# A change to a kernel

A Trainium2 kernel in raw Bass. Each change is traced through the code before it is run; then its result is given, and at the end why.

## The inputs

From the reference program:

~~~python
D_MODEL = 1024
BATCH = 1
SEQ = 512
DEPTH = 2
MLA_HEADS = 4
MLA_Q_RANK = 256
MLA_KV_RANK = 128
MLA_NOPE = 64
MLA_ROPE = 32
MLA_V = 64
MLA_Q_BLOCK = 128
SC_WIDTH = 256
SC_KERNEL = 3
CF_WIDTH = 256
CF_KERNEL = 31
GQ_HEADS = 4
GQ_KV_HEADS = 2
GQ_HEAD_DIM = 64
WINDOW = 128
BLOCK = 128
ROPE_THETA = 10000.0
N_EXPERTS = 16
EXPERT_FF = 1024
EC_CAPACITY_FACTOR = 2
LN_EPS = 1e-5
RMS_EPS = 1e-6
DEEPNORM_ALPHA = (2 * DEPTH) ** 0.25
DEEPNORM_BETA = (8 * DEPTH) ** -0.25
NEG_INF = -1e30
IN_SPLITS = (MLA_Q_RANK, MLA_KV_RANK, MLA_ROPE,
             SC_WIDTH, SC_WIDTH, SC_WIDTH,
             CF_WIDTH, CF_WIDTH,
             GQ_HEADS * GQ_HEAD_DIM, GQ_KV_HEADS * GQ_HEAD_DIM, GQ_KV_HEADS * GQ_HEAD_DIM)
D_IN = sum(IN_SPLITS)
D_MIX = MLA_HEADS * MLA_V + SC_WIDTH + CF_WIDTH + GQ_HEADS * GQ_HEAD_DIM
kernel_name = "hybrid_parallel_mla_conv_swa_ecmoe_encoder"
_drawn_inputs = setup_inputs
def setup_inputs(seed: int = 0) -> dict:
    key = jax.random.key(seed)
    ks = jax.random.split(key, 24)
    L = DEPTH
    x = jax.random.normal(ks[0], (BATCH, SEQ, D_MODEL), jnp.float32)
    offset = jax.random.randint(ks[1], (BATCH, 1), 0, 1024, dtype=jnp.int32)
    positions = (offset + jnp.arange(SEQ, dtype=jnp.int32)[None, :]).astype(jnp.int32)
    return {
        "x": x,
        "positions": positions,
        "w_in": _normal(ks[2], (L, D_MODEL, D_IN), D_MODEL ** -0.5),
        "q_norm_g": 1.0 + _normal(ks[3], (L, MLA_Q_RANK), 0.02),
        "w_uq": _normal(ks[4], (L, MLA_Q_RANK, MLA_HEADS * (MLA_NOPE + MLA_ROPE)), MLA_Q_RANK ** -0.5),
        "kv_norm_g": 1.0 + _normal(ks[5], (L, MLA_KV_RANK), 0.02),
        "w_ukv": _normal(ks[6], (L, MLA_KV_RANK, MLA_HEADS * (MLA_NOPE + MLA_V)), MLA_KV_RANK ** -0.5),
        "sconv_w": _normal(ks[7], (L, SC_KERNEL, SC_WIDTH), SC_KERNEL ** -0.5),
        "cconv_w": _normal(ks[8], (L, CF_KERNEL, CF_WIDTH), CF_KERNEL ** -0.5),
        "cconv_b": _normal(ks[9], (L, CF_WIDTH), 0.02),
        "cnorm_g": 1.0 + _normal(ks[10], (L, CF_WIDTH), 0.02),
        "cnorm_b": _normal(ks[11], (L, CF_WIDTH), 0.02),
        "sink": _normal(ks[12], (L, GQ_HEADS), 0.5),
        "w_out": _normal(ks[13], (L, D_MIX, D_MODEL), DEEPNORM_BETA * D_MIX ** -0.5),
        "ln1_g": 1.0 + _normal(ks[14], (L, D_MODEL), 0.02),
        "ln1_b": _normal(ks[15], (L, D_MODEL), 0.02),
        "w_router": _normal(ks[16], (L, D_MODEL, N_EXPERTS), D_MODEL ** -0.5),
        "b_router": _normal(ks[17], (L, N_EXPERTS), 0.01),
        "w_gate": _normal(ks[18], (L, N_EXPERTS, D_MODEL, EXPERT_FF), D_MODEL ** -0.5),
        "w_up": _normal(ks[19], (L, N_EXPERTS, D_MODEL, EXPERT_FF), D_MODEL ** -0.5),
        "w_down": _normal(ks[20], (L, N_EXPERTS, EXPERT_FF, D_MODEL), DEEPNORM_BETA * EXPERT_FF ** -0.5),
        "ln2_g": 1.0 + _normal(ks[21], (L, D_MODEL), 0.02),
        "ln2_b": _normal(ks[22], (L, D_MODEL), 0.02),
    }
def setup_inputs(seed=0):
    import zlib
    import numpy as np
    out = dict(_drawn_inputs(seed))
    spreads = {}
    factors = {'q_norm_g': 8.0,
     'kv_norm_g': 8.0,
     'cconv_b': 8.0,
     'cnorm_g': 8.0,
     'cnorm_b': 8.0,
     'sink': 29.314,
     'b_router': 8.0}
    for name, (base, spread) in spreads.items():
        noise = np.random.default_rng([zlib.crc32(name.encode()), seed]).standard_normal(out[name].shape)
        drawn = base * np.exp(spread * noise) if base else spread * noise
        out[name] = __import__('jax').numpy.asarray(drawn.astype(out[name].dtype))
    for name, factor in factors.items():
        out[name] = (out[name] * factor).astype(out[name].dtype)
    return out
~~~

## The kernel

This version passes the check below. Parts that the changes do not touch are left out, as marked.

~~~python
from contextlib import ExitStack
import concourse.bass as bass
import numpy as np
from concourse import mybir
F32 = mybir.dt.float32
F32R = mybir.dt.float32r
I32 = mybir.dt.int32
I16 = mybir.dt.int16
U32 = mybir.dt.uint32
ALU = mybir.AluOpType
ACT = mybir.ActivationFunctionType
AX_X = mybir.AxisListType.X
P = 128
DEPTH, D, S = 2, 1024, 512
KD = D // P
NT = S // P
MLA_H, NOPE, ROPE, VD = 4, 64, 32, 64
QK = NOPE + ROPE
Q_RANK, KV_RANK = 256, 128
GQ_H, GQ_D = 4, 64
SC_K, CF_K, CF_W = 3, 31, 256
N_EXP, FF, CAP = 16, 1024, 64
PAIRS = N_EXP // 2
LN_EPS, RMS_EPS = 1e-5, 1e-6
ALPHA = (2 * DEPTH) ** 0.25
MLA_SCALE = float(QK) ** -0.5
GQ_SCALE = float(GQ_D) ** -0.5
CF_G, CF_A, SC_C, SC_H, SC_B, KV, GQK, QLAT, GQQ, GQV, KROPE = 0, 2, 4, 6, 8, 10, 11, 12, 14, 16, 17
N_IN = 18
IN_SLOTS = N_IN // 2
RING = 16
SLOT = 2 * FF
HI_AT = IN_SLOTS
X_HI_AT = HI_AT + 2
WOUT_AT = X_HI_AT + 2
LN1_AT = WOUT_AT + D // P // 2
MOE_AT = LN1_AT + 1
PAIR_CHUNKS = 3 * KD
LN2_AT = MOE_AT + PAIRS * PAIR_CHUNKS
CHUNKS = -(-(LN2_AT + 1) // RING) * RING
BODY_PAIRS = 2
assert BODY_PAIRS * PAIR_CHUNKS % RING == 0
def loads(slot, last):
    return sum(n % RING == slot and not HI_AT <= n < WOUT_AT for n in range(min(last, LN2_AT) + 1))
PAR = {}
_at = 0
for _name, _n in (("sconv", 2 * SC_K), ("cconv", 2 * CF_K), ("cconv_b", 2), ("cnorm_g", 2), ("cnorm_b", 2),
                  ("q_g", 2), ("kv_g", 1), ("sink", GQ_H), ("b_router", N_EXP)):
    PAR[_name] = _at
    _at += _n
N_PAR = _at
IDENT, ONES, ROT_A, ROT_D, BAND, FREQ = 0, P, 2 * P, 3 * P, 4 * P, 4 * P + 3 * P
N_CONST = FREQ + 1
TWO_PI_1 = 6.28125
TWO_PI_2 = float(np.float32(np.floor((2 * np.pi - TWO_PI_1) * 2**20) / 2**20))
TWO_PI_3 = float(np.float32(2 * np.pi - TWO_PI_1 - TWO_PI_2))
ROUND = 1.5 * 2.0**23
PI_BELOW = 3.1415925
TILE_ORDER = (0, 2, 1, 3)
def bank_uses():
    order = []
    for place, t in enumerate(TILE_ORDER):
        for half in range(2):
            order.append((("xT", t, half), 4 + (2 * place + half) % 4))
    for i in range(N_IN):
        order.append((("in", i), i % 4))
        if i == QLAT + 1:
            order += [(("ssq", 0), 4), (("mean",), 6), (("rotD", 0), 7)]
        if i == GQQ + 1:
            order += [(("ssq", 1), 5)]
        if i == GQV:
            order += [(("rotD", 1), 4), (("rotD", 2), 6)]
    order += [(("var",), 7), (("gvT",), 5)]
    order += [(("qup", h), 4 + h) for h in range(MLA_H)]
    order += [(("kup", 0), 4), (("kup", 1), 5), (("vup", 0), 6), (("vup", 1), 7)]
    order += [(("rotQ",), 6), (("rotK",), 2)]
    order += [(("YD", 0), 5), (("YD", 1), 6)]
    for i in range(NT * GQ_H):
        order += [(("SD", i), (0, 1, 4, 7)[i % 4]), (("TD", i), 2 + i % 2)]
    order += [(("YA", 0), 4), (("YA", 1), 7)]
    for i in range(NT * MLA_H):
        order += [(("SA", i), (0, 1, 5, 6)[i % 4]), (("TA", i), 2 + i % 2)]
    for t in range(NT):
        order += [(("mix", t, n), (2 * t + n) % 4) for n in range(2)]
        order += [(("x1T", t, half), 4 + half) for half in range(2)]
    order += [(("logits",), 6), (("affT",), 7), (("slotT",), 6)]
    place, count = {}, [0] * 8
    for name, bank in order:
        place[name] = (bank, count[bank])
        count[bank] += 1
    first = list(count)
    pair = [(("xsT", half), 6 + half) for half in range(2)]
    pair += [(("G", n), n) for n in range(2)] + [(("U", n), 2 + n) for n in range(2)]
    pair += [(("hT", half), 6 + half) for half in range(2)]
    pair += [(("O", n), 4 + n) for n in range(2)]
    pair += [(("Y", t, n), 6 + n) for t in range(NT) for n in range(2)]
    for name, bank in pair:
        place[name] = (bank, count[bank])
        count[bank] += 1
    per_pair = [c - f for c, f in zip(count, first)]
    total = [f + PAIRS * q for f, q in zip(first, per_pair)]
    return place, per_pair, total
USES, PER_PAIR, PER_LAYER = bank_uses()
def trunk(nc, x_in, positions, w_in, w_uq, w_ukv, w_router, params, w_out, ln1, ln2, w_gate, w_up, w_down,
          consts, iota, out):
    x1_rows = nc.dram_tensor("x1_rows", (S, D), F32, kind="Internal").ap()
    with ExitStack() as ctx:
        def sb(name, shape, dt=F32):
            return ctx.enter_context(nc.sbuf_tensor(name, shape, dt))
        def sem(name):
            return ctx.enter_context(nc.semaphore(name))
        with nc.sbuf_tensor("w_lo", [P, IN_SLOTS, SLOT], F32R) as w_lo, \
                nc.sbuf_tensor("w_hi", [P, 2, SLOT], F32R) as w_hi, \
                nc.sbuf_tensor("x_hi", [P, KD, S], F32R) as x_hi:
# ... lines 115 to 119 left out
        par = sb("par", [P, N_PAR])
        wq = sb("wq", [P, 2, MLA_H * QK])
        wkv = sb("wkv", [P, MLA_H * (NOPE + VD)])
        wr = sb("wr", [P, KD, N_EXP])
        X = sb("X", [P, NT, D])
        with nc.sbuf_tensor("x_low", [P, KD, S], F32R) as x_lo:
# ... lines 126 to 136 left out
        def view(flat, at, *shape):
            n = int(np.prod(shape))
            v = flat[:, at:at + n]
            if len(shape) == 2:
                v = v.rearrange("p (a b) -> p a b", b=shape[1])
            return v
# ... lines 143 to 149 left out
        pt_a = view(Xf, 0, 4, S)
        pt_d = view(Xf, 0, GQ_H, 3 * P)
        p_d = view(Xf, 2048, GQ_H, 3 * P)
        p_a = view(Xf, 2048, 4, S)
        tmp_d = view(Xf, 2048, 3, S)
        Qh = view(work, 0, MLA_H, S)
        Kh = view(work, 2048, MLA_H, S)
        mix = view(work, 4096, 8, S)
        YA, YB, YC, YD = 0, 2, 4, 6
        qlat = view(work, 8192, 2, S)
        V = view(work, 8192, NT, MLA_H * VD)
# ... lines 161 to 171 left out
        G = view(work, 10240, S)
# ... lines 173 to 186 left out
        slot_f = stat[:, 160:168]
        slot_gate = stat[:, 168:176]
        c_rms, c_ln = stat[:, 176:177], stat[:, 177:178]
        aff = view(work, 7168 + 384, NT, N_EXP)
        banks = [ctx.enter_context(nc.psum_tensor(f"bank{i}", [P, 512], F32)) for i in range(8)]
        slot_full = [sem(f"slot_full{i}") for i in range(RING)]
        chunk_free = sem("chunk_free")
        bank_full = [sem(f"bank_full{i}") for i in range(8)]
        bank_free = [sem(f"bank_free{i}") for i in range(8)]
        consts_in, x_in_sem, pos_in = sem("consts_in"), sem("x_in_sem"), sem("pos_in")
        params_in = sem("params_in")
        x_hi_ready, w_hi_ready, w_lo0_ready, w_lo_ready = (
            sem(n) for n in ("x_hi_ready", "w_hi_ready", "w_lo0_ready", "w_lo_ready"))
        small_ready = sem("small_ready")
        x_ready, x_stored, x_back = sem("x_ready"), sem("x_stored"), sem("x_back")
        angles_ready, sines_ready, trig_ready = sem("angles_ready"), sem("sines_ready"), sem("trig_ready")
        prod_ready, sconv_ready, yb_ready = sem("prod_ready"), sem("sconv_ready"), sem("yb_ready")
        cconv_ready, cdev_ready, csq_ready = sem("cconv_ready"), sem("cdev_ready"), sem("csq_ready")
        rnorm_ready, lat_ready, z_ready, th_ready, yc_ready = (
            sem(n) for n in ("rnorm_ready", "lat_ready", "z_ready", "th_ready", "yc_ready"))
        rot_d_out, rope_d_ready = sem("rot_d_out"), sem("rope_d_ready")
        cos_a_done, rope_a_ready = sem("cos_a_done"), sem("rope_a_ready")
        dmax_ready, dexp_done, dp_ready, pvd_done = (
            sem(n) for n in ("dmax_ready", "dexp_done", "dp_ready", "pvd_done"))
        amax_ready, ap_ready, pva_done = sem("amax_ready"), sem("ap_ready"), sem("pva_done")
        var_ready, rstd_ready = sem("var_ready"), sem("rstd_ready")
        x1_ready, x1_stored, y_init = sem("x1_ready"), sem("x1_stored"), sem("y_init")
        nmr_ready, centred, gained, biased = (sem(n) for n in ("nmr_ready", "centred", "gained", "biased"))
        lsub_ready, lexp_done, aff_ready, slots_ready, route_ready = (
            sem(n) for n in ("lsub_ready", "lexp_done", "aff_ready", "slots_ready", "route_ready"))
        cur_ready = sem("cur_ready")
        xs_full = [sem(f"xs_full{i}") for i in range(2)]
        g_ready = sem("g_ready")
        dve_step, act_step, pool_step = sem("dve_step"), sem("act_step"), sem("pool_step")
        passed = {e: sem(f"passed_{e}") for e in ("dve", "act", "pool", "pe")}
        def at(lay, per_layer, n):
            return lay * per_layer + n
        def bank_count(name, lay, more, pair):
            bank, nth = USES[name]
            if isinstance(pair, int) and pair == 0:
                return bank, lay * PER_LAYER[bank] + (nth + more)
            return bank, lay * PER_LAYER[bank] + pair * PER_PAIR[bank] + (nth + more)
        def full(eng, name, lay, pair=0):
            bank, n = bank_count(name, lay, 1, pair)
            eng.wait_ge(bank_full[bank], n)
        def read_out(eng, name, lay, pair=0):
            bank, n = bank_count(name, lay, 2, pair)
            eng.wait_ge(bank_free[bank], n)
        def before(eng, name, lay, pair=0):
            bank, n = bank_count(name, lay, 1, pair)
            eng.wait_ge(bank_free[bank], n)
        def B(name):
            return banks[USES[name][0]]
        def fullsem(name):
            return bank_full[USES[name][0]]
        def freesem(name):
            return bank_free[USES[name][0]]
        class Steps:
            def __init__(self, eng, s):
                self.eng, self.sem, self.n = eng, s, 0
            def did(self, ins):
                ins.then_inc(self.sem, 1)
                self.n += 1
            def wait(self):
                self.eng.wait_ge(self.sem, self.n)
            def restart(self):
                self.eng.drain()
                self.eng.sem_clear(self.sem)
                self.n = 0
        block = ctx.enter_context(nc.Block())
        @block.sync
        def _(sp):
            sp.dma_start(cst[:], consts).then_inc(consts_in, 16)
            sp.dma_start(slot_iota[:], iota).then_inc(consts_in, 16)
            with sp.Fori(0, DEPTH) as lay:
                for n in [*range(HI_AT), *range(WOUT_AT, LN1_AT + 1)]:
                    sp.wait_ge(chunk_free, at(lay, CHUNKS, n + 1))
                    slot = n % RING
                    if n < HI_AT:
                        src, dst = w_in[lay, n], ring[:, slot]
                    elif n < LN1_AT:
                        k = 2 * (n - WOUT_AT)
                        src = w_out[lay, k * P:(k + 2) * P].rearrange("(c p) f -> p c f", p=P)
# ... lines 270 to 285 left out
        def slot_in(eng, lay, n, body=0):
            slot = n % RING
            count = lay * (16 * loads(slot, CHUNKS)) + 16 * loads(slot, n)
            if not isinstance(body, int):
                count = count + body * (16 * BODY_PAIRS * PAIR_CHUNKS // RING)
            eng.wait_ge(slot_full[slot], count)
        @block.tensor
        def _(pe):
            mm = nc.tensor.matmul
            def transposed(name, lay, src, n_blocks, pair=0, retire=0):
                before(pe, name, lay, pair)
                for c in range(n_blocks):
                    ins = nc.tensor.transpose(B(name)[:, c * P:(c + 1) * P], src[:, c * P:(c + 1) * P], ident)
                    if c == 0 and retire:
                        ins.then_inc(chunk_free, retire)
                ins.then_inc(fullsem(name), 1)
# ... lines 302 to 308 left out
            with pe.Fori(0, DEPTH) as lay:
# ... lines 310 to 317 left out
                def w_parts(n):
                    return [a.rearrange("p (c f) -> p c f", c=KD) for a in (w_hi[:, n % 2], w_lo[:, n])]
                def project(i, passes, first=True, last=True):
                    n, fc = i // 2, i % 2
                    hi, lo = w_parts(n)
                    for number, (w, x) in enumerate(passes):
                        w, x = (hi, lo)[w], (x_hi, x_lo)[x]
                        for k in range(KD):
                            ins = mm(B(("in", i))[:, :], w[:, k, fc * P:(fc + 1) * P], x[:, k, :],
                                     start=(first and number == 0 and k == 0),
                                     stop=(last and number == len(passes) - 1 and k == KD - 1))
                            if fc == 0 and number == 0 and k == 0 and i > 0:
                                ins.then_inc(chunk_free, 1)
                    return ins
                HI_HI, HI_LO, LO_HI = (0, 0), (0, 1), (1, 0)
# ... lines 333 to 380 left out
                def window(n):
                    return max(n - 1, 0), min(n + 2, NT)
                def d_scores(i):
                    n, h = divmod(i, GQ_H)
                    lo, hi = window(n)
                    rows = slice(64 * (h // 2), 64 * (h // 2) + 64)
                    before(pe, ("SD", i), lay)
                    mm(B(("SD", i))[:, 0:(hi - lo) * P], gq[rows, h % 2, n * P:(n + 1) * P],
                       gk[rows, lo * P:hi * P], start=True, stop=True).then_inc(fullsem(("SD", i)), 1)
                read_out(pe, ("in", GQV), lay)
                transposed(("gvT",), lay, gv_turned, NT)
                pe.wait_ge(params_in, at(lay, 64, 64))
                pe.wait_ge(lat_ready, at(lay, 3, 3))
                for h in range(MLA_H):
                    name = ("qup", h)
                    before(pe, name, lay)
# ... lines 397 to 408 left out
                for j in range(2):
                    name = ("vup", j)
                    before(pe, name, lay)
                    for e in range(2):
                        t = 2 * j + e
                        ins = mm(B(name)[:, e * 256:(e + 1) * 256], kvlat[:, t * P:(t + 1) * P],
                                 wkv[:, MLA_H * NOPE:], start=True, stop=True)
                    ins.then_inc(fullsem(name), 1)
                pe.wait_ge(rope_d_ready, at(lay, 3, 3))
                d_scores(0)
                d_scores(1)
                r = slice(NOPE, QK)
                before(pe, ("rotQ",), lay)
                for h in range(MLA_H):
                    read_out(pe, ("qup", h), lay)
                    pe.sem_inc(passed["pe"], 1)
                    ins = mm(B(("rotQ",))[ROPE * h:ROPE * (h + 1), :], rot_a[r, r], Qh[r, h, :], start=True, stop=True)
                ins.then_inc(fullsem(("rotQ",)), 1)
                read_out(pe, ("in", KROPE), lay)
                before(pe, ("rotK",), lay)
                pe.sem_inc(passed["pe"], 1)
                mm(B(("rotK",))[r, :], rot_a[r, r], Kh[r, 0, :], start=True, stop=True).then_inc(fullsem(("rotK",)), 1)
                def d_values(n, j):
                    lo, hi = window(n)
                    if n == 0:
                        before(pe, ("YD", j), lay)
                    for e in range(2):
                        read_out(pe, ("TD", n * GQ_H + 2 * j + e), lay)
                    for kb in range(hi - lo):
                        for e in range(2):
                            h = 2 * j + e
                            ins = mm(B(("YD", j))[64 * e:64 * e + 64, n * P:(n + 1) * P],
                                     gv[:, lo + kb, 64 * j:64 * j + 64], pt_d[:, h, kb * P:(kb + 1) * P],
                                     start=(kb == 0), stop=(kb == hi - lo - 1))
                    ins.then_inc(pvd_done if n < NT - 1 else fullsem(("YD", j)), 1)
                d_scores(2)
                d_scores(3)
                read_out(pe, ("gvT",), lay)
                def a_scores(i):
                    h, t = 2 * (i // 8) + i % 2, i // 2 % NT
                    before(pe, ("SA", i), lay)
                    mm(B(("SA", i))[:, :], Qh[0:QK, h, t * P:(t + 1) * P], Kh[0:QK, h, :], start=True, stop=True)\
                        .then_inc(fullsem(("SA", i)), 1)
                for i in range(NT * GQ_H):
                    n, h = divmod(i, GQ_H)
                    lo, hi = window(n)
                    pe.wait_ge(dp_ready, at(lay, NT * GQ_H, i + 1))
                    before(pe, ("TD", i), lay)
                    for kb in range(hi - lo):
                        ins = nc.tensor.transpose(B(("TD", i))[:, kb * P:(kb + 1) * P],
                                                  p_d[:, h, kb * P:(kb + 1) * P], ident)
                    ins.then_inc(fullsem(("TD", i)), 1)
                    if i + 4 < NT * GQ_H:
                        d_scores(i + 4)
                    elif i + 4 == NT * GQ_H:
                        pe.wait_ge(rope_a_ready, at(lay, 5, 5))
                        for j in range(MLA_H // 2):
                            read_out(pe, ("kup", j), lay)
                        a_scores(0)
                    elif i + 4 == NT * GQ_H + 1:
                        a_scores(1)
                    if h % 2 == 0 and i > 0:
                        d_values((i - 1) // GQ_H, (i - 1) % GQ_H // 2)
                def a_values(j, t):
                    if t == 0:
                        if j == 0:
                            read_out(pe, ("vup", 0), lay)
                            read_out(pe, ("vup", 1), lay)
                        before(pe, ("YA", j), lay)
                    for e in range(2):
                        read_out(pe, ("TA", 8 * j + 2 * t + e), lay)
                    for k in range(NT):
                        for e in range(2):
                            h = 2 * j + e
                            ins = mm(B(("YA", j))[64 * e:64 * e + 64, t * P:(t + 1) * P],
                                     V[:, k, h * VD:(h + 1) * VD], pt_a[:, (2 * t + e) % 4, k * P:(k + 1) * P],
                                     start=(k == 0), stop=(k == NT - 1))
                    ins.then_inc(pva_done if t < NT - 1 else fullsem(("YA", j)), 1)
                d_values(NT - 1, 1)
                for i in range(NT * MLA_H):
                    pe.wait_ge(ap_ready, at(lay, NT * MLA_H, i + 1))
                    before(pe, ("TA", i), lay)
                    for k in range(NT):
# ... lines 492 to 494 left out
                    for later in ((2, 3, 4) if i == 0 else (i + 4,)):
                        if later < NT * MLA_H:
                            a_scores(later)
                    if i % 2 == 0 and i > 0:
                        a_values((i - 2) // 8, (i - 2) // 2 % NT)
                a_values(1, NT - 1)
                def router(t, retire=0):
                    for half in range(2):
                        pe.wait_ge(x1_ready, at(lay, 2 * NT, 2 * t + half + 1))
                        transposed(("x1T", t, half), lay, X[:, t, half * 512:half * 512 + 512], 4,
                                   retire=retire if half == 1 else 0)
                    for k in range(KD):
                        if k % 4 == 0:
                            read_out(pe, ("x1T", t, k // 4), lay)
                        ins = mm(B(("logits",))[:, t * N_EXP:(t + 1) * N_EXP], x1T[:, k, t * P:(t + 1) * P],
                                 wr[:, k, :], start=(k == 0), stop=(k == KD - 1))
                    return ins
# ... lines 512 to 516 left out
                for t in range(NT):
                    for n in range(2):
                        name = ("mix", t, n)
                        before(pe, name, lay)
                        for k in (4, 5, 2, 3, 6, 7, 0, 1):
                            if t == 0 and n == 0 and k % 2 == 0:
                                slot_in(pe, lay, WOUT_AT + k // 2)
                                if k == 0:
# ... lines 525 to 545 left out
                with pe.Fori(0, PAIRS // BODY_PAIRS) as body:
                    for b in range(BODY_PAIRS):
# ... lines 548 to 554 left out
                        for part, kind in enumerate("GU"):
                            for n in range(2):
                                before(pe, (kind, n), lay, pair)
                            for k in range(KD):
# ... lines 559 to 561 left out
                                for n in range(2):
                                    for e in range(2):
                                        ins = mm(B((kind, n))[64 * e:64 * e + 64, :], xsT[:, k, 64 * e:64 * e + 64],
                                                 w[:, e, n * 512:(n + 1) * 512], start=(k == 0), stop=(k == KD - 1))
                                        if n == 0 and e == 0 and part + k > 0:
                                            ins.then_inc(chunk_free, 1)
                                    if k == KD - 1:
# ... lines 569 to 609 left out
        def _(v):
            step = Steps(v, dve_step)
            did, wait = step.did, step.wait
            def hold(s, n):
                v.wait_ge(s, n)
                v.sem_inc(passed["dve"], 1)
# ... lines 616 to 648 left out
            def half_stats(t, n):
                did(nc.vector.bn_stats(bn[:, t, 6 * n:6 * n + 6], X[:, t, n * 512:(n + 1) * 512]))
            def variance(lay, t, second):
                wait()
                nc.vector.bn_aggr(mv[:, t, :], bn[:, t, :]).then_inc(var_ready, 1)
                v.wait_ge(var_ready, at(lay, 2 * NT, 4 * second + t + 1))
            def layer_norm(lay, t, gains, second, done):
# ... lines 656 to 661 left out
                for n in range(2):
                    cols = slice(n * 512, (n + 1) * 512)
                    v.wait_ge(dve_step, step.n - 1 + n)
                    nc.vector.scalar_tensor_tensor(out=X[:, t, cols], in0=X[:, t, cols], scalar=rstd[:, t:t + 1],
                                                   in1=gains[:, D + n * 512:D + (n + 1) * 512],
                                                   op0=ALU.mult, op1=ALU.add).then_inc(done, 1)
            with v.Fori(0, DEPTH) as lay:
                step.restart()
# ... lines 670 to 704 left out
                with v.Fori(1, CF_K) as tap:
                    for j in range(2):
                        v.wait_ge(dve_step, tap * 2 + (start - 3 + j))
                        nc.vector.scalar_tensor_tensor(
                            out=mix[:, YC + j], in0=u[:, j, bass.ds(tap, S)],
                            scalar=par[:, bass.ds(tap + (PAR["cconv"] + j * CF_K), 1)],
                            in1=mix[:, YC + j], op0=ALU.mult, op1=ALU.add).then_inc(dve_step, 1)
                step.n += 2 * (CF_K - 1)
                wait()
                for j in range(2):
                    c = PAR["cconv_b"] + j
                    nc.vector.tensor_scalar(mix[:, YC + j], mix[:, YC + j], 0.5, par[:, c:c + 1], ALU.mult, ALU.add)\
                        .then_inc(cconv_ready, 1)
                did(nc.vector.tensor_scalar(halfgb, par[:, PAR["cnorm_g"]:PAR["cnorm_g"] + 4], 0.5, None, ALU.mult))
                hold(prod_ready, at(lay, 2, 2))
                for k in range(SC_K):
                    for j in range(2):
# ... lines 722 to 724 left out
                        else:
                            v.wait_ge(dve_step, step.n - 1 if (j == 0 or k < SC_K - 1) else step.n)
                            ins = nc.vector.scalar_tensor_tensor(
                                out=scc[:, j], in0=prod[:, j, k:k + S], scalar=par[:, c:c + 1],
                                in1=scc[:, j], op0=ALU.mult, op1=ALU.add)
                            if k < SC_K - 1:
                                did(ins)
                            else:
                                ins.then_inc(sconv_ready, 1)
                for j in range(2):
# ... lines 735 to 737 left out
                    nc.vector.scalar_tensor_tensor(
                        out=mix[:, YC + j], in0=B(("mean",))[:, :], scalar=-1.0 / CF_W, in1=mix[:, YC + j],
                        op0=ALU.mult, op1=ALU.add).then_inc(freesem(("mean",)) if j else cdev_ready, 1)
                v.wait_ge(rnorm_ready, at(lay, 3, 1))
                nc.vector.scalar_tensor_tensor(out=kvlat, in0=kvlat, scalar=par[:, PAR["kv_g"]:PAR["kv_g"] + 1],
# ... lines 743 to 761 left out
                for j in range(2):
                    nc.vector.tensor_scalar(mix[:, YC + j], mix[:, YC + j], halfgb[:, j:j + 1], halfgb[:, 2 + j:3 + j],
                                            ALU.mult, ALU.add).then_inc(z_ready, 1)
                v.wait_ge(th_ready, at(lay, 2, 2))
                for j in range(2):
                    nc.vector.scalar_tensor_tensor(out=mix[:, YC + j], in0=csq[:, j], scalar=1.0, in1=mix[:, YC + j],
                                                   op0=ALU.add, op1=ALU.mult).then_inc(yc_ready, 1)
                def d_width(n):
                    return (0 if n > 0 else P), ((min(n + 2, NT) - max(n - 1, 0)) * P)
                def d_max(i):
                    n, h = divmod(i, GQ_H)
                    off, w = d_width(n)
                    if i >= GQ_H:
                        full(v, ("TD", i - GQ_H), lay)
                        v.sem_inc(passed["dve"], 1)
                    full(v, ("SD", i), lay)
                    v.sem_inc(passed["dve"], 1)
                    ins = nc.vector.tensor_tensor_reduce(p_d[:, h, 0:w], B(("SD", i))[:, 0:w], band[:, off:off + w],
                                                         1.0, -3.0e38, ALU.add, ALU.max, mx[:, i:i + 1])
                    ins.then_inc(freesem(("SD", i)), 1)
                    read_out(v, ("SD", i), lay)
                    c = PAR["sink"] + h
                    nc.vector.tensor_scalar(nmx[:, i:i + 1], mx[:, i:i + 1], par[:, c:c + 1], -1.0,
                                            ALU.max, ALU.mult).then_inc(dmax_ready, 1)
                def d_norm(i):
                    n, h = divmod(i, GQ_H)
                    off, w = d_width(n)
                    v.wait_ge(dexp_done, at(lay, NT * GQ_H, i + 1))
                    did(nc.vector.tensor_tensor(rs[:, i:i + 1], rs[:, i:i + 1], snk[:, i:i + 1], ALU.add))
                    wait()
                    did(nc.vector.reciprocal(rinv[:, i:i + 1], rs[:, i:i + 1]))
                    wait()
                    nc.vector.tensor_scalar(p_d[:, h, 0:w], p_d[:, h, 0:w], rinv[:, i:i + 1], None, ALU.mult)\
                        .then_inc(dp_ready, 1)
                hold(rope_d_ready, at(lay, 3, 3))
                def a_max(i):
                    full(v, ("SA", i), lay)
                    v.sem_inc(passed["dve"], 1)
                    nc.vector.tensor_reduce(nmx[:, i:i + 1], B(("SA", i))[:, :], AX_X, ALU.max, negate=True)\
                        .then_inc(amax_ready, 1)
                def a_norm(i):
                    read_out(v, ("SA", i), lay)
                    did(nc.vector.reciprocal(rinv[:, i:i + 1], rs[:, i:i + 1]))
                    wait()
                    nc.vector.tensor_scalar(p_a[:, i % 4], p_a[:, i % 4], rinv[:, i:i + 1], None, ALU.mult)\
                        .then_inc(ap_ready, 1)
                r = slice(NOPE, QK)
                def k_rope():
                    tmp = mix[r, YA]
                    hold(cos_a_done, at(lay, 3, 1))
                    full(v, ("rotK",), lay)
                    nc.vector.tensor_tensor(tmp, B(("rotK",))[r, :], sin_a[r, :], ALU.mult)\
                        .then_inc(freesem(("rotK",)), 1)
                    read_out(v, ("rotK",), lay)
                    for h in (1, 2, 3, 0):
                        ins = nc.vector.tensor_tensor(Kh[r, h, :], Kh[r, 0, :], tmp, ALU.add)
                    ins.then_inc(rope_a_ready, 1)
                def q_rope(h):
                    tmp = mix[r, YA + (h + 1) % 2]
                    if h % 2 == 0:
                        hold(cos_a_done, at(lay, 3, 2 + h // 2))
                    own = slice(ROPE * h, ROPE * (h + 1))
                    full(v, ("rotQ",), lay)
                    v.sem_inc(passed["dve"], 1)
                    ins = nc.vector.tensor_tensor(tmp, B(("rotQ",))[own, :], sin_a[own, :], ALU.mult)
                    if h < MLA_H - 1:
                        did(ins)
                        wait()
                    else:
                        ins.then_inc(freesem(("rotQ",)), 1)
                        read_out(v, ("rotQ",), lay)
                    nc.vector.tensor_tensor(Qh[r, h, :], Qh[r, h, :], tmp, ALU.add).then_inc(rope_a_ready, 1)
                d_max(0)
                d_max(1)
                for i in range(NT * GQ_H):
                    if i + 2 < NT * GQ_H:
                        d_max(i + 2)
                    else:
                        a_max(i + 2 - NT * GQ_H)
                    d_norm(i)
                    if i == 0:
                        k_rope()
                    elif i <= MLA_H:
                        q_rope(i - 1)
                a_norm(0)
                for j in range(2):
                    full(v, ("YD", j), lay)
                    nc.vector.tensor_copy(mix[:, YD + j], B(("YD", j))[:, :]).then_inc(freesem(("YD", j)), 1)
                a_max(2)
                for i in range(1, NT * MLA_H):
                    if i + 2 < NT * MLA_H:
                        a_max(i + 2)
                    a_norm(i)
                for j in range(2):
                    full(v, ("YA", j), lay)
                    nc.vector.tensor_copy(mix[:, YA + j], B(("YA", j))[:, :]).then_inc(freesem(("YA", j)), 1)
                ln1_gb = ring[:, LN1_AT % RING]
                hold(x_back, at(lay, 16, 16))
                slot_in(v, lay, LN1_AT)
                v.sem_inc(passed["dve"], 1)
                for t in range(NT):
                    for n in range(2):
                        name = ("mix", t, n)
                        full(v, name, lay)
                        cols = slice(n * 512, (n + 1) * 512)
                        nc.vector.scalar_tensor_tensor(out=X[:, t, cols], in0=X[:, t, cols], scalar=ALPHA,
                                                       in1=B(name)[:, :], op0=ALU.mult, op1=ALU.add)\
                            .then_inc(freesem(name), 1)
                        read_out(v, name, lay)
# ... lines 871 to 878 left out
                br = par[:, PAR["b_router"]:PAR["b_router"] + N_EXP].unsqueeze(1).broadcast_to([P, NT, N_EXP])
                nc.vector.tensor_tensor(lg, lgp, br, ALU.add).then_inc(freesem(("logits",)), 1)
                read_out(v, ("logits",), lay)
                v.sem_inc(passed["dve"], 1)
# ... lines 883 to 886 left out
                hold(lexp_done, at(lay, 1, 1))
                did(nc.vector.tensor_reduce(lsum, lg, AX_X, ALU.add))
                wait()
                did(nc.vector.reciprocal(lsum, lsum))
# ... lines 891 to 927 left out
                def expert_pair(pair, last=False):
# ... lines 929 to 940 left out
                    for t in range(NT):
                        for n in range(2):
                            name = ("Y", t, n)
                            cols = slice(n * 512, (n + 1) * 512)
                            full(v, name, lay, pair)
                            nc.vector.tensor_tensor(X[:, t, cols], X[:, t, cols], B(name)[:, :], ALU.add)\
                                .then_inc(freesem(name), 1)
                            if last:
# ... lines 949 to 959 left out
                    if last:
                        hold(gained, at(lay, 2, 2))
                        nc.vector.tensor_tensor(X[:, 1], X[:, 1], ln2_gb[:, D:2 * D], ALU.add).then_inc(x_ready, 2)
                        layer_norm(lay, NT - 1, ln2_gb, 1, x_ready)
                with v.Fori(0, PAIRS // BODY_PAIRS - 1) as body:
# ... lines 965 to 969 left out
        def _(ac):
# ... lines 971 to 983 left out
            with ac.Fori(0, DEPTH) as lay:
                step.restart()
                nc.scalar.preload_act_table_set("exp_and_others")
                def arrived(i):
                    if i % 2 == 1 and 3 <= i < 2 * IN_SLOTS - 3:
                        w_high((i + 3) // 2)
                def w_high(n):
                    if n >= 2:
                        full(ac, ("in", 2 * n - 3), lay)
                    slot_in(ac, lay, n)
                    act(w_hi[:, n % 2], ring[:, n], ACT.Copy).then_inc(w_hi_ready, 1)
# ... lines 995 to 1007 left out
                def copy_out(name, dst, src=None, scale=1.0, frees=True):
                    if name[0] == "in":
                        arrived(name[1])
                    full(ac, name, lay)
                    ins = act(dst, B(name)[:, :] if src is None else src, ACT.Copy, scale=scale)
                    if frees:
                        ins.then_inc(freesem(name), 1)
                    return ins
# ... lines 1016 to 1036 left out
                def inverse_root(name, dst, n, eps):
                    full(ac, name, lay)
                    act(dst, B(name)[:, :], ACT.Ln, scale=1.0 / n, bias=eps).then_inc(freesem(name), 1)
                    read_out(ac, name, lay)
                    act(dst, dst, ACT.Exp, scale=-0.5).then_inc(rnorm_ready, 1)
# ... lines 1042 to 1064 left out
                def d_exp(i):
                    n, h = divmod(i, GQ_H)
                    w = (min(n + 2, NT) - max(n - 1, 0)) * P
                    ac.wait_ge(dmax_ready, at(lay, NT * GQ_H, i + 1))
                    did(act(p_d[:, h, 0:w], p_d[:, h, 0:w], ACT.Exp, bias=nmx[:, i:i + 1], accum_out=rs[:, i:i + 1]))
                    c = PAR["sink"] + h
                    wait()
                    act(snk[:, i:i + 1], par[:, c:c + 1], ACT.Exp, bias=nmx[:, i:i + 1]).then_inc(dexp_done, 1)
                def d_turned(i):
                    n, h = divmod(i, GQ_H)
                    w = (min(n + 2, NT) - max(n - 1, 0)) * P
                    if i == 0:
                        ac.wait_ge(yc_ready, at(lay, 2, 2))
                        ac.wait_ge(yb_ready, at(lay, 2, 2))
                    if n > 0:
                        ac.wait_ge(pvd_done, at(lay, 2 * (NT - 1), 2 * (n - 1) + h // 2 + 1))
                    full(ac, ("TD", i), lay)
                    act(pt_d[:, h, 0:w], B(("TD", i))[:, 0:w], ACT.Copy).then_inc(freesem(("TD", i)), 1)
                def a_exp(i):
                    if i < 3:
                        full(ac, ("TD", NT * GQ_H - 3 + i), lay)
                    elif i > 3:
                        full(ac, ("TA", i - 4), lay)
                    ac.wait_ge(amax_ready, at(lay, NT * MLA_H, i + 1))
                    act(p_a[:, i % 4], B(("SA", i))[:, :], ACT.Exp, bias=nmx[:, i:i + 1],
                        accum_out=rs[:, i:i + 1]).then_inc(freesem(("SA", i)), 1)
                def a_turned(i):
                    if i == 0:
                        full(ac, ("YD", 0), lay)
                        full(ac, ("YD", 1), lay)
                    if i >= 4:
                        j, t = (i - 4) // 8, (i - 4) // 2 % NT
                        if t < NT - 1:
                            ac.wait_ge(pva_done, at(lay, 2 * (NT - 1), (NT - 1) * j + t + 1))
                        else:
                            full(ac, ("YA", j), lay)
                    full(ac, ("TA", i), lay)
                    act(pt_a[:, i % 4], B(("TA", i))[:, :], ACT.Copy).then_inc(freesem(("TA", i)), 1)
                d_exp(0)
                d_exp(1)
                for i in range(NT * GQ_H):
                    if i + 2 < NT * GQ_H:
                        d_exp(i + 2)
                    else:
                        a_exp(i + 2 - NT * GQ_H)
                    d_turned(i)
                a_turned(0)
                a_exp(2)
                for i in range(1, NT * MLA_H):
                    if i + 2 < NT * MLA_H:
                        a_exp(i + 2)
                    a_turned(i)
                full(ac, ("YA", 1), lay)
                ac.dma_start(X[:], out.rearrange("(t p) f -> p t f", p=P)).then_inc(x_back, 16)
                def x1_turned(t):
                    ac.wait_ge(x1_ready, at(lay, 2 * NT, 2 * t + 2))
                    ac.dma_start(x1_rows[t * P:(t + 1) * P], X[:, t]).then_inc(x1_stored, 16)
                    for half in range(2):
                        name = ("x1T", t, half)
                        full(ac, name, lay)
                        act(x1T[:, 4 * half:4 * half + 4, t * P:(t + 1) * P],
                            B(name)[:, :].rearrange("p (c f) -> p c f", c=4), ACT.Copy).then_inc(freesem(name), 1)
# ... lines 1127 to 1137 left out
                        def quarter_copies(kind, dst):
                            for half in range(2):
                                full(ac, (kind, half), lay, pair)
                                act(dst[:, 4 * half:4 * half + 4, :].rearrange("p c f -> p (c f)"),
                                    B((kind, half))[:, :], ACT.Copy).then_inc(freesem((kind, half)), 1)
# ... lines 1143 to 1155 left out
            ac.wait_ge(x1_stored, 16 * NT * DEPTH)
        @block.gpsimd
        def _(g):
            step = Steps(g, pool_step)
            did, wait = step.did, step.wait
            tt = nc.gpsimd.tensor_tensor
            def hold(s, n):
                g.wait_ge(s, n)
                g.sem_inc(passed["pool"], 1)
# ... lines 1165 to 1169 left out
            def mean_part(lay, t):
                hold(rstd_ready, at(lay, 2 * NT, NT + t + 1))
                nc.gpsimd.tensor_scalar(nmr[:, t:t + 1], mv[:, t, 0:1], rstd[:, t:t + 1], -1.0, ALU.mult, ALU.mult)\
                    .then_inc(nmr_ready, 1)
            def inverse_deviation(lay, t, second):
                hold(var_ready, at(lay, 2 * NT, 4 * second + t + 1))
                did(nc.gpsimd.tensor_scalar(rstd[:, t:t + 1], mv[:, t, 1:2], LN_EPS, None, ALU.add))
                wait()
                tt(rstd[:, t:t + 1], rstd[:, t:t + 1], half_neg, ALU.pow).then_inc(rstd_ready, 1)
            with g.Fori(0, DEPTH) as lay:
                step.restart()
                def w_low(n):
                    hold(w_hi_ready, at(lay, IN_SLOTS, n + 1))
                    tt(w_lo[:, n], ring[:, n], w_hi[:, n % 2].bitcast(F32), ALU.subtract)\
                        .then_inc(w_lo_ready, 1)
# ... lines 1185 to 1188 left out
                    hold(freesem(("in", SC_H + j)), bank_count(("in", SC_H + j), lay, 2, 0)[1])
                    tt(prod[:, j, 1:1 + S], prod[:, j, 1:1 + S], scc[:, j], ALU.mult).then_inc(prod_ready, 1)
                for n in range(6, IN_SLOTS):
                    w_low(n)
                hold(sconv_ready, at(lay, 2, 2))
                for j in range(2):
                    hold(freesem(("in", SC_B + j)), bank_count(("in", SC_B + j), lay, 2, 0)[1])
                    tt(mix[:, YB + j], mix[:, YB + j], scc[:, j], ALU.mult).then_inc(yb_ready, 1)
                for j, buf in enumerate((gk, gq[:, 0], gq[:, 1])):
                    hold(freesem(("rotD", j)), bank_count(("rotD", j), lay, 2, 0)[1])
                    did(tt(buf, buf, cos_d[:], ALU.mult))
                    wait()
                    tt(buf, buf, tmp_d[:, j], ALU.add).then_inc(rope_d_ready, 1)
                r = slice(NOPE, QK)
                hold(rope_d_ready, at(lay, 3, 3))
                hold(fullsem(("rotK",)), bank_count(("rotK",), lay, 1, 0)[1])
                tt(Kh[r, 0, :], Kh[r, 0, :], cos_a[r, :], ALU.mult).then_inc(cos_a_done, 1)
                hold(fullsem(("rotQ",)), bank_count(("rotQ",), lay, 1, 0)[1])
                for h in range(0, MLA_H, 2):
                    tt(Qh[r, h:h + 2, :], Qh[r, h:h + 2, :], cos_a[r, :].unsqueeze(1).broadcast_to([ROPE, 2, S]),
                       ALU.mult).then_inc(cos_a_done, 1)
                hold(cos_a_done, at(lay, 3, 3))
                for t in range(NT):
                    inverse_deviation(lay, t, 0)
                hold(route_ready, at(lay, 1, 1))
                hold(x1_stored, at(lay, 16 * NT, 16 * NT))
                def gather(b, pair, count):
                    nc.gpsimd.tensor_copy(cur[:, b:b + 1], slot_i[:, bass.ds(pair, 1)]).then_inc(cur_ready, 1)
                    hold(cur_ready, count)
                    nc.gpsimd.indirect_dma_start(xs[:, b, :], None, x1_rows,
                                                 bass.IndirectOffsetOnAxis(ap=cur[:, b:b + 1], axis=0))\
                        .then_inc(xs_full[b], 16)
                for b in range(BODY_PAIRS):
                    gather(b, b, at(lay, PAIRS, b + 1))
                with g.Fori(1, PAIRS // BODY_PAIRS) as body:
                    for b in range(BODY_PAIRS):
                        bank, nth = USES[("xsT", 1)]
                        hold(bank_full[bank], lay * PER_LAYER[bank] + body * (BODY_PAIRS * PER_PAIR[bank])
                             + ((b - BODY_PAIRS) * PER_PAIR[bank] + nth + 1))
                        gather(b, body * BODY_PAIRS + b, lay * PAIRS + body * BODY_PAIRS + (b + 1))
                ln2_gb = ring[:, LN2_AT % RING]
                slot_in(g, lay, LN2_AT)
                g.sem_inc(passed["pool"], 1)
# ... lines 1232 to 1237 left out
                hold(gained, at(lay, 2, 1))
                tt(X[:, 0], X[:, 0], ln2_gb[:, D:2 * D], ALU.add).then_inc(biased, 1)
                inverse_deviation(lay, 2, 1)
                hold(centred, at(lay, 2, 2))
# ... lines 1242 to 1252 left out
    for at, block in ((ROT_A, ROPE), (ROT_D, GQ_D)):
# ... lines 1254 to 1263 left out
def lay_out(a):
    sizes = (256, 128, 32, 256, 256, 256, 256, 256, 256, 128, 128)
    ends = np.cumsum(sizes)
    q_lat, kv, k_rope, sc_b, sc_c, sc_h, cf_a, cf_g, gq_q, gq_k, gq_v = (
        np.arange(e - n, e) for e, n in zip(ends, sizes))
    gq_q = gq_q.reshape(GQ_H, GQ_D)[[0, 2, 1, 3]].ravel()
    order = np.concatenate([cf_g, cf_a, sc_c, sc_h, sc_b, kv, gq_k, q_lat, gq_q, gq_v])
    w_in = np.zeros((DEPTH, D, IN_SLOTS * 256), np.float32)
    w_in[:, :, :len(order)] = a["w_in"][:, :, order]
    w_in[:, :, len(order) + NOPE:len(order) + QK] = a["w_in"][:, :, k_rope]
    w_in = w_in.reshape(DEPTH, KD, P, IN_SLOTS, 256).transpose(0, 3, 2, 1, 4).reshape(DEPTH, IN_SLOTS, P, SLOT)
    ukv = a["w_ukv"].reshape(DEPTH, KV_RANK, MLA_H, 2, 64).transpose(0, 1, 3, 2, 4).reshape(DEPTH, KV_RANK, -1)
    def on_partitions(v):
        n = v.shape[-1] // P
        return v.reshape(DEPTH, -1, n, P).transpose(0, 3, 2, 1).reshape(DEPTH, P, -1)
    def every(v):
        return np.broadcast_to(v[:, None, :], (DEPTH, P, v.shape[-1]))
# ... lines 1281 to 1290 left out
def kernel(**inputs):
    import concourse.bacc as bacc
    from concourse.bass_utils import run_bass_kernel_spmd
    nc = bacc.Bacc("TRN2", target_bir_lowering=False, num_devices=1)
    arrays = {k: np.ascontiguousarray(v) for k, v in lay_out({k: np.asarray(v) for k, v in inputs.items()}).items()}
    aps = {k: nc.dram_tensor(k, v.shape, mybir.dt.from_np(v.dtype), kind="ExternalInput").ap()
           for k, v in arrays.items()}
    out = nc.dram_tensor("out", (S, D), F32, kind="ExternalOutput").ap()
    trunk(nc, **aps, out=out)
    r = run_bass_kernel_spmd(nc, [arrays], core_ids=[0])
    return r.results[0]["out"].reshape(1, S, D)
~~~

## The check

Each version is built for the chip and then run in the instruction-level simulator with its race detector on. The run must end, and the outputs must be finite and agree with the reference within bounds. A version can fail by a data race, a semaphore race, a deadlock, NaN or inf, wrong values, a read of memory that it has not written, or a refusal by the build. The simulator fills memory that was never written with NaN and refuses most reads of bytes that still belong to an earlier tile.

## Change 1, to the kernel above

~~~diff
--- before.py
+++ after.py
@@ -73,10 +73,10 @@
     order += [(("var",), 7), (("gvT",), 5)]
     order += [(("qup", h), 4 + h) for h in range(MLA_H)]
     order += [(("kup", 0), 4), (("kup", 1), 5), (("vup", 0), 6), (("vup", 1), 7)]
-    order += [(("rotQ",), 6), (("rotK",), 2)]
+    order += [(("rotQ",), 7), (("rotK",), 6)]
     order += [(("YD", 0), 5), (("YD", 1), 6)]
     for i in range(NT * GQ_H):
-        order += [(("SD", i), (0, 1, 4, 7)[i % 4]), (("TD", i), 2 + i % 2)]
+        order += [(("SD", i), (0, 1, 4)[i % 3]), (("TD", i), 2 + i % 2)]
     order += [(("YA", 0), 4), (("YA", 1), 7)]
     for i in range(NT * MLA_H):
         order += [(("SA", i), (0, 1, 5, 6)[i % 4]), (("TA", i), 2 + i % 2)]
@@ -205,7 +205,8 @@
         rnorm_ready, lat_ready, z_ready, th_ready, yc_ready = (
             sem(n) for n in ("rnorm_ready", "lat_ready", "z_ready", "th_ready", "yc_ready"))
         rot_d_out, rope_d_ready = sem("rot_d_out"), sem("rope_d_ready")
-        cos_a_done, rope_a_ready = sem("cos_a_done"), sem("rope_a_ready")
+        cos_a_done, rope_k_ready, keys_ready, queries_ready = (
+            sem(n) for n in ("cos_a_done", "rope_k_ready", "keys_ready", "queries_ready"))
         dmax_ready, dexp_done, dp_ready, pvd_done = (
             sem(n) for n in ("dmax_ready", "dexp_done", "dp_ready", "pvd_done"))
         amax_ready, ap_ready, pva_done = sem("amax_ready"), sem("ap_ready"), sem("pva_done")
@@ -442,7 +443,6 @@
                                      start=(kb == 0), stop=(kb == hi - lo - 1))
                     ins.then_inc(pvd_done if n < NT - 1 else fullsem(("YD", j)), 1)
                 d_scores(2)
-                d_scores(3)
                 read_out(pe, ("gvT",), lay)
                 def a_scores(i):
                     h, t = 2 * (i // 8) + i % 2, i // 2 % NT
@@ -458,14 +458,15 @@
                         ins = nc.tensor.transpose(B(("TD", i))[:, kb * P:(kb + 1) * P],
                                                   p_d[:, h, kb * P:(kb + 1) * P], ident)
                     ins.then_inc(fullsem(("TD", i)), 1)
-                    if i + 4 < NT * GQ_H:
-                        d_scores(i + 4)
-                    elif i + 4 == NT * GQ_H:
-                        pe.wait_ge(rope_a_ready, at(lay, 5, 5))
+                    if i + 3 < NT * GQ_H:
+                        d_scores(i + 3)
+                    if i + 4 == NT * GQ_H:
+                        pe.wait_ge(keys_ready, at(lay, 1, 1))
+                        pe.wait_ge(queries_ready, at(lay, MLA_H, MLA_H))
                         for j in range(MLA_H // 2):
                             read_out(pe, ("kup", j), lay)
                         a_scores(0)
-                    elif i + 4 == NT * GQ_H + 1:
+                    if i + 4 == NT * GQ_H + 1:
                         a_scores(1)
                     if h % 2 == 0 and i > 0:
                         d_values((i - 1) // GQ_H, (i - 1) % GQ_H // 2)
@@ -813,9 +814,7 @@
                     nc.vector.tensor_tensor(tmp, B(("rotK",))[r, :], sin_a[r, :], ALU.mult)\
                         .then_inc(freesem(("rotK",)), 1)
                     read_out(v, ("rotK",), lay)
-                    for h in (1, 2, 3, 0):
-                        ins = nc.vector.tensor_tensor(Kh[r, h, :], Kh[r, 0, :], tmp, ALU.add)
-                    ins.then_inc(rope_a_ready, 1)
+                    nc.vector.tensor_tensor(Kh[r, 0, :], Kh[r, 0, :], tmp, ALU.add).then_inc(rope_k_ready, 1)
                 def q_rope(h):
                     tmp = mix[r, YA + (h + 1) % 2]
                     if h % 2 == 0:
@@ -830,7 +829,7 @@
                     else:
                         ins.then_inc(freesem(("rotQ",)), 1)
                         read_out(v, ("rotQ",), lay)
-                    nc.vector.tensor_tensor(Qh[r, h, :], Qh[r, h, :], tmp, ALU.add).then_inc(rope_a_ready, 1)
+                    nc.vector.tensor_tensor(Qh[r, h, :], Qh[r, h, :], tmp, ALU.add).then_inc(queries_ready, 1)
                 d_max(0)
                 d_max(1)
                 for i in range(NT * GQ_H):
@@ -839,10 +838,10 @@
                     else:
                         a_max(i + 2 - NT * GQ_H)
                     d_norm(i)
-                    if i == 0:
+                    if i == 1:
                         k_rope()
-                    elif i <= MLA_H:
-                        q_rope(i - 1)
+                    elif i % 2 == 1 and i <= 2 * MLA_H + 1:
+                        q_rope(i // 2 - 1)
                 a_norm(0)
                 for j in range(2):
                     full(v, ("YD", j), lay)
@@ -1207,7 +1206,11 @@
                 for h in range(0, MLA_H, 2):
                     tt(Qh[r, h:h + 2, :], Qh[r, h:h + 2, :], cos_a[r, :].unsqueeze(1).broadcast_to([ROPE, 2, S]),
                        ALU.mult).then_inc(cos_a_done, 1)
-                hold(cos_a_done, at(lay, 3, 3))
+                hold(rope_k_ready, at(lay, 1, 1))
+                for h in range(1, MLA_H):
+                    ins = nc.gpsimd.tensor_copy(Kh[r, h, :], Kh[r, 0, :])
+                ins.then_inc(keys_ready, 1)
+                hold(keys_ready, at(lay, 1, 1))
                 for t in range(NT):
                     inverse_deviation(lay, t, 0)
                 hold(route_ready, at(lay, 1, 1))
~~~

### Trace

1. Hunks in order.
- `bank_uses`: `rotQ` goes from bank 6 to 7, `rotK` from bank 2 to 6, and `SD` from four banks (0,1,4,7) to three (0,1,4).
- Semaphores: `rope_a_ready` goes; `rope_k_ready`, `keys_ready` and `queries_ready` arrive.
- PE: the early `d_scores(3)` is dropped. The loop issues `d_scores(i + 3)`, and two waits replace the one on `rope_a_ready`.
- DVE `k_rope`: only `Kh[r, 0]` is written, with `rope_k_ready`.
- DVE `q_rope`: increments `queries_ready`.
- DVE loop: `k_rope` runs at i = 1 and `q_rope(i // 2 - 1)` at odd i from 3 to 9.
- Pool: `hold(cos_a_done, 3)` is replaced by a hold on `rope_k_ready`, three copies of `Kh[r, 0]` to heads 1..3, `keys_ready`, and a hold on it.

2. Bank sequences after the edit.
- Bank 7: `vup 1`, `rotQ`, `YA 1`.
- Bank 6: `vup 0`, `rotK`, `YD 1`, then `SA` 3, 7, and so on.
- Bank 4: `kup 0`, SD 2, 5, 8, 11, 14, `YA 0`.
- Bank 0: the last "in", SD 0, 3, …, 15, then SA 0.
- Bank 1: SD 1, 4, …, 13, then SA 1.
- Bank 2: the last "in", then TD 0.

All counts come from `USES` and `PER_LAYER`, computed from this list, so thresholds move with it. The order of issue must match the list within each bank. PE issues SD 0 and SD 1, rotQ, rotK, SD 2, then the loop; YD 1 first comes at i = 4 and YA 1 later still. Every bank agrees.

3. Can PE stall for ever at rotQ or rotK? `before(rotQ)` now needs `vup 1` freed, and `before(rotK)` needs `vup 0` freed. The vup evacuations are in left-out lines. The printed ACT code from `d_exp(0)` on and the printed DVE code from `d_max(0)` on contain none, so they come earlier on their queues. The old text needed both banks free before PE's loop (old rotQ in 6, old SD 3 in 7), so they depend on nothing PE issues from the loop on. The old SD 3 wait stood after rotQ and rotK, though; could a vup copy need those? Nothing printed before `d_exp(0)` or `d_max(0)` waits for rotQ or rotK; the DVE's rotQ and rotK waits are inside its later loop. This closes as far as the printed lines go.

4. First trips of the D loop. SD 2 takes bank 4 after kup 0. DVE runs `d_max(0)`, `d_max(1)`, then at i = 0 `d_max(2)` and `d_norm(0)`, giving dp_ready 1. PE i = 0: TD 0 in bank 2, then `d_scores(3)` in bank 0, where `before` needs SD 0 freed by `d_max(0)`; that is done. DVE i = 1: `d_max(3)`, `d_norm(1)`, `k_rope`. `k_rope` holds `cos_a_done` 1; Pool gives it after `rope_d_ready` 3 and rotK full, both already produced. PE i = 1 has dp_ready 2 and issues SD 4 in bank 1. In general DVE trip i needs SD i+2, issued at PE trip i-1, which needs `d_norm(i-1)`. No cycle forms.

5. Middle trip, PE i = 4. It issues TD 4 and `d_scores(7)` in bank 1 (SD 4 freed), then `d_values(0, 1)`, whose `before(YD 1)` in bank 6 needs rotK freed. The DVE freed it in `k_rope` at its i = 1, before `d_norm(4)` gave the dp_ready 5 that PE has passed. Closed by `then_inc(freesem(("rotK",)), 1)`.

6. Last trips: does the three-bank ring lock with SA 0? PE i = 12 issues SD 15 in bank 0, then waits for keys, queries and kup, and `before(SA 0)` needs SD 15 freed. That is `d_max(15)` at DVE i = 13, needing TD 11 and SD 15 full, both issued. The DVE gets there after `d_norm(12)`, which needs `dexp_done` 13. ACT runs `d_exp(12)` in its trip 10, then `d_turned(10)`, which needs pvd_done 2·1+1+1 = 4; that is `d_values(1, 1)` at PE i = 8. ACT's `d_exp(13)` comes before `d_turned(11)`, and `d_turned(12)` needs pvd_done 5 from PE i = 10. All precede the wait, so PE gets out. At i = 13 SA 1 in bank 1 needs SD 13, freed at DVE i = 11. The DVE's `a_max(0)` is at i = 14. No deadlock here.

7. `queries_ready` counts 4: odd i = 3, 5, 7, 9 give heads 0..3 (3//2-1 = 0, 9//2-1 = 3). i = 1 takes the `k_rope` arm, and i = 11 fails `i <= 9`. All four come before DVE i = 12. q_rope(0) holds `cos_a_done` 2 and q_rope(2) holds 3; Pool issues both increments before its new wait on `rope_k_ready`, so no circle with `k_rope` arises.

8. The new Pool copies. `Kh[r, h, :]` and `Kh[r, 0, :]` are fp32 SBUF on partitions 64..95, legal for GpSimd. The source is complete because `hold(rope_k_ready, ...)` follows the DVE add. Only the last copy increments `keys_ready`; does that cover heads 1 and 2? The Trainium skill's TensorE page calls GPSIMD strict FIFO per Q7. Its GPSIMD page warns that cores are not mutually synchronised, yet a completion needs all eight cores and drained writes. Each core therefore finished its part of the earlier copies first. The copies read no other copy's output. PE's `keys_ready` wait thus covers heads 1..3, and head 0 through Pool's wait.

9. What did the removed `hold(cos_a_done, 3)` order? Pool's Qh products are awaited by the DVE in q_rope(0) and q_rope(2), and PE waits for `queries_ready`. Pool's later work waits for `var_ready`, which the DVE raises after those. In layer 2, Pool's writes to Kh follow `route_ready` of layer 1, after all PE reads. No gap is left.

10. Semaphore races on moved banks. Pool waits for `bank_full[6]` (rotK); the next increment there is YD 1, behind rotK's free, which follows `cos_a_done` 1, after Pool's wait. `bank_full[7]` (rotQ) is likewise followed next by YA 1, behind q_rope(3). `bank_free` increments on 6 and 7 alternate engines but each is gated by `before`. Semaphores grow by a net two, from about 95, under the 256 on the core, of which some are reserved.

11. Scratch lifetimes. `tmp` in `mix[r, YA]` and `mix[r, YA + 1]` now lives until DVE i = 9. The printed writer of YA after that is the final copy on the same engine. `k_rope` uses YA, q_rope(0) YA+1, q_rope(1) YA; between the first and third come many waited DVE steps. `sin_a`'s location is left out. It is now read up to i = 9; of the printed buffers, `pt_d` is already being filled near the old q_rope trips, and `pt_a`'s tail only after queries_ready.

12. PSUM conflicts. rotQ's four quadrants are read only after the single `fullsem` on the last matmul, and the matmuls complete in order. SD i+3 overwrites a bank only after `d_max(i)`'s reduce, the bank's only reader, increments its free. YA 0 follows SD 14 in bank 4 by `before`.

13. Weighing: no fault was found in what is printed. The riskiest new access is PE's read of `Kh[0:QK, h, :]` for heads 1..3 written by Pool, closed by `pe.wait_ge(keys_ready, at(lay, 1, 1))`. Left-out vup evacuations and `sin_a` leave a small doubt. The forecast is a pass.

Verdict before the run: it passes the check (chance of passing: 88 in 100).

### Result

The version passed the check.

## Why change 1 passed

A near version failed with a semaphore race:

~~~text
SemaphoreRace: DVE (I-2791) increments semaphore 163:rope_a_ready from 1 to 2 and is not ordered after Pool (I-4533)'s wait for it >= 1, which can be met by Pool (I-4527) (incremented it to 1) and also by this update: on hardware the wait may pass after either.
~~~

From that version to this one:

~~~diff
--- before.py
+++ after.py
@@ -206,5 +206,6 @@
             sem(n) for n in ("rnorm_ready", "lat_ready", "z_ready", "th_ready", "yc_ready"))
         rot_d_out, rope_d_ready = sem("rot_d_out"), sem("rope_d_ready")
-        cos_a_done, rope_k_ready, rope_a_ready = sem("cos_a_done"), sem("rope_k_ready"), sem("rope_a_ready")
+        cos_a_done, rope_k_ready, keys_ready, queries_ready = (
+            sem(n) for n in ("cos_a_done", "rope_k_ready", "keys_ready", "queries_ready"))
         dmax_ready, dexp_done, dp_ready, pvd_done = (
             sem(n) for n in ("dmax_ready", "dexp_done", "dp_ready", "pvd_done"))
@@ -461,5 +462,6 @@
                         d_scores(i + 3)
                     if i + 4 == NT * GQ_H:
-                        pe.wait_ge(rope_a_ready, at(lay, 5, 5))
+                        pe.wait_ge(keys_ready, at(lay, 1, 1))
+                        pe.wait_ge(queries_ready, at(lay, MLA_H, MLA_H))
                         for j in range(MLA_H // 2):
                             read_out(pe, ("kup", j), lay)
@@ -828,5 +830,5 @@
                         ins.then_inc(freesem(("rotQ",)), 1)
                         read_out(v, ("rotQ",), lay)
-                    nc.vector.tensor_tensor(Qh[r, h, :], Qh[r, h, :], tmp, ALU.add).then_inc(rope_a_ready, 1)
+                    nc.vector.tensor_tensor(Qh[r, h, :], Qh[r, h, :], tmp, ALU.add).then_inc(queries_ready, 1)
                 d_max(0)
                 d_max(1)
@@ -1208,6 +1210,6 @@
                 for h in range(1, MLA_H):
                     ins = nc.gpsimd.tensor_copy(Kh[r, h, :], Kh[r, 0, :])
-                ins.then_inc(rope_a_ready, 1)
-                hold(rope_a_ready, at(lay, 5, 1))
+                ins.then_inc(keys_ready, 1)
+                hold(keys_ready, at(lay, 1, 1))
                 for t in range(NT):
                     inverse_deviation(lay, t, 0)
~~~

The weakest place is the hand-over after `k_rope`. Two engines then work at once: Pool copies `Kh[r, 0]` into three heads while DVE runs `q_rope`. Nothing orders DVE's query adds after Pool's copies, since q_rope(0) needs only `cos_a_done` 2, which Pool issues before its `rope_k_ready` wait.

In the near version both engines incremented `rope_a_ready`: one from Pool and four from DVE, five per layer. Pool waited on it at `at(lay, 5, 1)`. The message reports that wait: Pool's own I-4527 can raise the semaphore to 1, and DVE's I-2791, from 1 to 2, is ordered neither after the wait nor after Pool's increment, so either update can meet it. The wait therefore did not prove the copies done.

The passing version separates the producers. `ins.then_inc(keys_ready, 1)` on Pool is the only increment of `keys_ready`, and `hold(keys_ready, at(lay, 1, 1))` asks for that one. DVE alone raises `queries_ready`, which PE awaits at `MLA_H`. The next layer's `keys_ready` increment lies behind that layer's `rope_k_ready`, so behind PE's earlier wait.

The deciding rule comes from the message: no unordered increment may also meet a wait.

On a chip. No chip run of this version is shown, and a pass in the simulator leaves that open.

The trace in hindsight. The forecast was right. Step 8 decided it, as far as it went: the last copy alone increments `keys_ready`, and PE waits for that. Step 7 counts the four `queries_ready` increments. The trace never asks why two names are needed; step 10 tests the shared-semaphore hazard only for the moved banks, so the separation of Pool's and DVE's increments is left implicit. Steps 3 and 11 rest on left-out lines, the vup evacuations and the place of `sin_a`. The pass settles both doubts for the simulator: no stall and no race was reported.

To carry over. When a change moves part of a counted job to a second engine, list the engines that increment each semaphore, and check that no wait for a low count can be met by the other engine's unordered increment.
